# A change to a kernel

A Trainium2 kernel in raw Bass. Each change is traced through the code before it is run; then its result is given, and at the end why.

## The inputs

From the reference program:

~~~python
D_MODEL = 2048
BATCH = 1
SEQ = 256
DEPTH = 1
CHUNK = 64
N_MEM = 256
NORM_EPS = 1e-6
NEG_INF = -1e30
A_HEADS = 8
A_HEAD_DIM = 128
A_WIDTH = A_HEADS * A_HEAD_DIM
A_LEFT_CHUNKS = 8
A_BAND = (A_LEFT_CHUNKS + 1) * CHUNK
REL_CLIP = 128
B_HEADS = 16
B_HEAD_DIM = 64
B_WIDTH = B_HEADS * B_HEAD_DIM
DECAY_LORA = 64
ICLR_LORA = 64
GN_EPS = 64e-5
C_HEADS = 4
C_HEAD_DIM = 256
C_WIDTH = C_HEADS * C_HEAD_DIM
IN_SPLITS = (A_WIDTH,) * 4 + (B_WIDTH,) * 4 + (DECAY_LORA, ICLR_LORA) + (C_WIDTH,) * 2 + (D_MODEL,) * 3
IN_COLS = sum(IN_SPLITS)
BRANCH_WIDTH = D_MODEL // 2
N_BRANCH = 3
ATTN_HEAD_DIM = 128
ATTN_HEADS = BRANCH_WIDTH // ATTN_HEAD_DIM
ATTN_WIDTH = ATTN_HEADS * ATTN_HEAD_DIM
MOBA_BLOCK = 256
MOBA_TOPK = 3
QUERY_CHUNK = 64
GLA_HEADS = 4
GLA_VAL_DIM = BRANCH_WIDTH // GLA_HEADS
GLA_KEY_DIM = GLA_VAL_DIM // 2
GLA_KEY_WIDTH = GLA_HEADS * GLA_KEY_DIM
GLA_VAL_WIDTH = GLA_HEADS * GLA_VAL_DIM
GLA_GATE_RANK = 16
GLA_GATE_TAU = 16.0
GLA_CHUNK = 64
def setup_inputs(seed=0):
    out = dict(first_inputs(seed))
    for name, value in second_inputs(seed + 1).items():
        if name != "x":
            out[name + "_2"] = value
    return out
def setup_inputs(seed=0):
    import zlib
    import numpy as np
    out = dict(_drawn_inputs(seed))
    spreads = {}
    factors = {'a_q_g': 8.0,
     'a_k_g': 7.344,
     'b_mu_w': 29.662,
     'b_k_k': 62.408,
     'b_ln_b': 6.51,
     'mem_norm_g': 8.0,
     'c_q_g': 8.0,
     'c_k_g': 8.0,
     'gla_b_2': 8.0,
     'gla_norm_w_2': 23.996,
     'norm2_w_2': 4.585,
     'final_norm_w_2': 8.481,
     'a_rel_bias': 3.554,
     'b_k_a': 3.817}
    for name, (base, spread) in spreads.items():
        noise = np.random.default_rng([zlib.crc32(name.encode()), seed]).standard_normal(out[name].shape)
        drawn = base * np.exp(spread * noise) if base else spread * noise
        out[name] = jnp.asarray(drawn.astype(out[name].dtype))
    for name, factor in factors.items():
        out[name] = (out[name] * factor).astype(out[name].dtype)
    return out
~~~

## The kernel

This version passes the check below. Parts that the changes do not touch are left out, as marked.

~~~python
from collections import Counter, namedtuple
from contextlib import ExitStack
import numpy as np
import concourse.bass as bass
from concourse import mybir
ALU = mybir.AluOpType
ACT = mybir.ActivationFunctionType
F32 = mybir.dt.float32
F32R = mybir.dt.float32r
U8 = mybir.dt.uint8
AX = mybir.AxisListType.X
P = 128
# ... lines 13 to 17 left out
CHUNK = 64
NC = T // CHUNK
NQ = 2 * NC
# ... lines 21 to 30 left out
LEVELS = 6
# ... lines 32 to 102 left out
STEPS = ([("prod", 4)] + [(f"{s}{l}", q) for l in range(1, LEVELS) for s, q in (("g", 2), ("x", 3))]
         + [(f"{s}{c}", q) for c in range(NC) for s, q in (("w", 2), ("u", 1), ("s", (3, 3, 2, 0)[c]))]
# ... lines 105 to 107 left out
def plan_fill():
    upto, n = {}, 0
    for p in range(-1, KB // 2):
        for step, quarters in FIRST_STEPS if p < 0 else STEPS:
            n += quarters
# ... lines 113 to 117 left out
def build(nc, dram, out):
# ... lines 119 to 125 left out
    with ExitStack() as ctx:
        sem_of = {}
        def sem(name):
            if name not in sem_of:
                sem_of[name] = ctx.enter_context(nc.semaphore(name))
            return sem_of[name]
        def sb(name, shape, dt=F32, where=ctx, align=32):
            return where.enter_context(nc.sbuf_tensor(name, shape, dt, align_bytes=align))
# ... lines 134 to 145 left out
        eye = sb("eye", [P, CHUNK])
        centre = sb("centre", [P, CHUNK])
# ... lines 148 to 150 left out
        m_level = [sb(f"m_level{l}", [P, CHUNK // 2], U8) for l in range(LEVELS)]
        m_level_t = [sb(f"m_level_t{l}", [P, CHUNK // 2], U8) for l in range(LEVELS)]
# ... lines 153 to 186 left out
        v1, v2, at = {}, {}, 0
        for name, rows in ROWS1:
            v1[name], at = at, at + rows
        n_rows1, at = at, 0
# ... lines 191 to 198 left out
        ps = ctx.enter_context(nc.psum_tensor("ps", [P, 4, 512], F32))
        psA, psB, psC, psD = (ps[:, b, :] for b in range(4))
        psAB, psCD = (ps[:, b:b + 2, :].rearrange("p a b -> p (a b)") for b in (0, 2))
        cross = [ps[:, 2 * e:2 * e + 2, :].rearrange("p a b -> p (a b)") for e in range(2)]
# ... lines 203 to 213 left out
        hn = gain[:, 0:48]
        r_z = [area(32, 2, T), area(34, 2, T)]
        lora, r_bo = area(36, T + 1), area(36, 2 * T)
        r_sg, r_kk, r_sq, r_rs = (area(38 + j, T) for j in range(4))
        r_cs, r_cm0, r_e1, r_e2 = (area(42 + 1.015625 * j, NC, CHUNK + 1) for j in range(4))
        r_k, r_r, r_v = area(46.0625, T), area(47.0625, T), area(48.0625, 2 * T)
        r_ar, r_bt, r_kt, r_rk = area(50.0625, NQ, 2 * CHUNK), area(54.0625, 2 * T), area(56.0625, 2 * T), area(58.0625, 2 * T)
        r_cm, r_x, r_xt, r_g = (area(60.0625 + 2 * j, NQ, CHUNK) for j in range(4))
        r_akr, r_arb = area(68.0625, NQ, 2 * CHUNK), area(72.0625, NQ, CHUNK)
        r_vt, r_btt, r_ktt = (area(74.0625 + 2 * j, NQ, CHUNK) for j in range(3))
        r_s = area(80.0625, 2 * (NC - 1), CHUNK)
        r_w, r_u, r_sf = (v.rearrange("p (a b) -> p a b", b=CHUNK) for v in (r_bt, r_kt, r_rs))
        r_dd, r_dsq, r_var = (v[:, :, :].rearrange("p a b -> p (a b)") for v in (r_vt, r_btt, r_ktt))
        r_t = r_dsq
        mg, sig, prod = area(32, 2, D), area(48, UNIT), area(52, UNIT)
        att_s, att_pt, att_t = [area(48, 2, T), area(50, 2, T)], area(52, 2, T), area(54, 2 * T)
        a_bias, a_hankel = [area(64, 2, T), area(66, 2, T)], [area(68, T), area(69, T)]
        ext = area(70, 384)[0:8, :]
        hn_sq = [area(64, UNIT), area(68, UNIT)]
        c_q, c_z = area(72, KB, T), area(56, KB, T)
        sig_c, sig_3 = area(0, 4 * UNIT), area(56, 4 * UNIT)
        mem_rows = [area(16, D), area(64, D)]
        mem_t = [area(4 * q, UNIT) for q in range(4)]
        mem_junk = [area(24, UNIT), area(28, UNIT)]
        mem_hi = [tiles4_of(v, q) for v in (mem_first, y_hi) for q in range(2)]
        c_k, c_v = area(24, KB, T), area(64, 2, BW)
        cq_sq, c_sq = [area(0, UNIT), area(4, UNIT)], [area(48, UNIT), area(52, UNIT)]
        c_bias = area(16, 2, T)
        q_qk = area(0, 2 * 2 * UNIT)
        q_q, q_k, q_v = area(0, KB, T), area(8, KB, T), area(16, 2, BW)
        q_bias, q_dist = [area(32, 2, T), area(34, 2, T)], area(36, 2, T)
        q_h, q_diag = [area(56 + 4 * j, UNIT) for j in range(4)], area(76, T)
        l_q, l_k, l_z = area(24, 4, T), area(28, 4, T), area(72, KB, T)
        l_down, l_up, l_v = area(80, T), area(18, 512), area(56, 2, BW)
        v_raw = [area(0, 3, T), area(3, 3, T)]
        v_cu, v_y, v_t = area(6, T + 2), area(8, KB, T), area(16, T)
        l_kv, l_e1, l_e2, l_qin, l_kin = area(17, T), area(20, T), area(21, T), area(22, T), area(23, T)
        l_exp, l_log, l_cs = area(0, 4 * T), area(12, 4 * T), area(52, 4 * T)
        l_at, l_kt, l_sq = area(64, 2, P), area(65, 2, P), area(66, 2, T)
        l_s = [area(68 + j, T) for j in range(3)]
        l_y = area(48, 2 * T)
        l_rs = area(50, T)
        scale_cols = gain[:, 0:T]
# ... lines 257 to 263 stand in the diff
            return v.unsqueeze(1).to_broadcast([P, n, w])
        block = ctx.enter_context(nc.Block())
        class Seen:
            def __init__(self, eng):
                self.eng, self.n = eng, Counter()
            def need(self, name, k=1):
                self.n[name] += k
                self.eng.wait_ge(sem(name), self.n[name])
            def skip(self, name, k=1):
                self.n[name] += k
        def wait_evacuated(eng, m):
            eng.wait_ge(sem(f"evacuated{m % 2}"), m // 2 + 1)
        def units_of(name):
            m0, body = phases[name]
            return range(first[m0], last_unit(m0 + body - 1) + 1)
        def run(unit, name):
            for n in units_of(name):
                unit(n)
        def filler(unit, names):
            todo = [n for name in names for n in units_of(name)]
            def fill(k=1):
                for _ in range(k):
                    if todo:
                        unit(todo.pop(0))
            fill.drain = lambda: fill(len(todo))
            return fill
        upto = plan_fill()
        def planned(unit):
            todo = list(range(units_of("B1")[0], units_of("gate_b0")[-1] + 1))
            def fill(p, step):
                while todo and todo[0] - first_todo < upto[p, step] // 4:
                    unit(todo.pop(0))
            def drain():
                while todo:
                    unit(todo.pop(0))
            first_todo = todo[0]
            fill.drain = drain
            return fill
        def head_rows(v, half):
            return v[:, 4 * half:4 * half + 4, :].rearrange("p h (t c) -> p t h c", t=2)
        def piece(v, j):
            return v[:, :, 512 * j:512 * j + 512]
        def halves(v):
# ... lines 307 to 398 left out
        def _(pool):
# ... lines 400 to 439 left out
            link(pool.tensor_tensor(eye[:], ident[:, 0:CHUNK], ident[:, CHUNK:P], ALU.add))
            link(pool.tensor_scalar(centre[:], eye[:], -1.0 / 64, None, ALU.add))
            for l in range(LEVELS):
# ... lines 443 to 445 left out
                mask(m_level[l][:], (pairs, ALU.is_lt, -w, pattern, 1), (pairs, ALU.is_lt, -2 * w, pattern, 1))
                mask(m_level_t[l][:], (pairs, ALU.is_lt, 0, pattern, 1), (pairs, ALU.is_lt, -w, pattern, 1))
# ... lines 448 to 452 left out
            pool.memset(r_g[:, :, :], 0.0)
            for z in (r_cm, r_akr):
                pool.memset(z[:, :, :], 0.0)
            pool.memset(r_arb[:, :, :], 0.0).then_inc(sem("masks_ready"), 1)
            for g in range(KB // 2):
                if g:
                    pool.wait_ge(sem("o_done"), g)
                pool.tensor_copy(r_x[:, :, :], each(eye[:], NQ, CHUNK))
                pool.tensor_copy(r_xt[:, :, :], each(eye[:], NQ, CHUNK)).then_inc(sem("inverse_reset"), 1)
# ... lines 462 to 506 left out
        def _(act):
# ... lines 508 to 511 left out
            def hi(n):
# ... lines 513 to 517 left out
                act.activation(in_slot(w_hi, n), w_raw[:, slot, 0:size], ACT.Copy).then_inc(sem("hi_done"), 1)
            def evacuate(m):
# ... lines 520 to 527 left out
                if kind == "lora":
                    act.activation(lora[:, 1:T + 1], g[:, 0:T], ACT.Copy).then_inc(done, 1)
                elif kind == "rwkv":
# ... lines 531 to 537 left out
                    act.activation(r_raw[e][:, 0:3, 1:T + 1], tiles[:, 0:3, :], ACT.Copy)
                    for q in range(3):
                        act.activation(r_d[e][:, q, :], tiles[:, q, :], ACT.Copy, scale=one_minus_mu[:, 8 * q + a:8 * q + a + 1])
                    act.activation(r_z[g % 2][:, e, :], tiles[:, 3, :], ACT.Silu).then_inc(done, 1)
                elif kind == "a_cols":
                    if a in (4, 5):
                        act.wait_ge(sem("scale0_ready"), 1)
                        for t in range(2):
                            ins = act.activation(a_v[:, t, 512 * (a - 4):512 * (a - 3)], g[:, t * 512:(t + 1) * 512], ACT.Copy,
                                                 scale=stat[:, 8 + t:9 + t])
                        ins.then_inc(done, 1)
                    elif a < 4:
                        act.activation(head_rows((a_q, a_k)[a // 2], a % 2), by_head, ACT.Copy).then_inc(done, 1)
                    else:
                        act.activation(a_z[:, 4 * (a - 6):4 * (a - 6) + 4, :], tiles, ACT.Silu).then_inc(done, 1)
                elif kind == "c_cols":
                    if a < 2:
                        act.activation(head_rows(c_q, a), by_head, ACT.Copy).then_inc(done, 1)
                    else:
                        act.activation(c_z[:, 4 * (a - 2):4 * (a - 2) + 4, :], tiles, ACT.Silu).then_inc(done, 1)
                elif kind == "l_cols":
                    if a in (2, 3):
                        act.activation(piece(l_v, a - 2), halves(g), ACT.Copy).then_inc(done, 1)
                    else:
                        dst = {0: l_q[:, :, :], 1: l_k[:, :, :], 4: l_z[:, 0:4, :], 5: l_z[:, 4:8, :]}[a]
                        act.activation(dst, tiles, ACT.Silu if a >= 4 else ACT.Copy).then_inc(done, 1)
                elif kind == "mem":
                    if a >= 2:
                        act.activation(piece(c_v, a - 2), halves(g), ACT.Copy).then_inc(done, 1)
                    else:
                        act.activation(head_rows(c_k, a), by_head, ACT.Copy).then_inc(done, 1)
                elif kind == "gla_down":
                    act.activation(l_down, g[:, 0:T], ACT.Copy).then_inc(done, 1)
                elif kind == "conv":
                    if a >= 2:
                        act.wait_ge(sem("conv_done"), a - 1)
                    act.activation(v_raw[a % 2][:, :, :], tiles[:, 0:3, :], ACT.Copy).then_inc(done, 1)
# ... lines 575 to 580 left out
                elif kind == "q_cols":
                    if a >= 4:
                        act.wait_ge(sem("scale1_ready"), 1)
                        for t in range(2):
                            ins = act.activation(q_v[:, t, 512 * (a - 4):512 * (a - 3)], g[:, t * 512:(t + 1) * 512], ACT.Copy,
                                                 scale=stat[:, 8 + t:9 + t])
                        ins.then_inc(done, 1)
                    else:
                        act.activation(q_qk[:, a * UNIT:(a + 1) * UNIT], g, ACT.Copy).then_inc(done, 1)
# ... lines 590 to 602 left out
            def cross_high(dst):
                seen.need("cross_turned")
                act.activation(dst, cross[(seen.n["cross_turned"] - 1) % 2], ACT.Copy).then_inc(sem("cross_hi"), 1)
# ... lines 606 to 624 left out
            def x_high(j):
                seen.need("cross_turned")
                for c in range(4):
                    k = 4 * j + c
                    ins = act.activation(h_hi[:, k, :], cross[j % 2][:, c * T:(c + 1) * T], ACT.Copy, scale=vec0[:, k:k + 1])
# ... lines 630 to 632 left out
            def x_high_scaled(j):
                act.wait_ge(sem("unit_used"), first[phases["Av"][0] + 1] + 2 * j + 2)
                act.wait_ge(sem("x_scaled"), j + 1)
                act.activation(tiles4(h_hi, j), x_h[j], ACT.Copy).then_inc(sem("x_hi"), 1)
# ... lines 637 to 652 left out
            def heads_norm(srcs, gains, size, bufs, fill, ready=lambda i: None):
# ... lines 654 to 667 left out
                for i, (v, half) in enumerate(halves):
                    act.wait_ge(sem("hn_turned"), n0 + i + 1)
                    for t in range(dt):
                        dst = v[:, 4 * half:4 * half + 4, :].rearrange("p (a b) c -> p a b c", b=dt)[:, :, t, :]
                        turned = cross[i % 2].rearrange("p (a b c) -> p a b c", b=dt, c=T)[:, :, t, :]
                        ins = act.activation(dst, turned, ACT.Copy, scale=g2(gains[i // 2], t))
# ... lines 674 to 677 left out
                for h in range(n_heads + 1):
                    if h < n_heads:
                        g = h0 + h
                        act.wait_ge(sem("max_ready"), g + 1)
                        s = att_s[g % 2]
                        for tt in range(2):
                            k, keys = 2 * (g % 2) + tt, key_range(which, tt)
                            ins = act.activation(s[:, tt, keys], s[:, tt, keys], ACT.Exp, bias=small[:, k:k + 1],
                                                 accum_out=small[:, 4 + k:5 + k])
                        ins.then_inc(sem("exp_done"), 1)
                    if h:
                        split_y(g0=h - 1, dt=dt)
                    fill(fills)
            def split_y(g0, dt):
                seen.need("y_t")
                act.activation(y_hi[:, g0 * dt:g0 * dt + dt, :].rearrange("p a b -> p (a b)"), att_t[:, 0:dt * T],
                               ACT.Copy).then_inc(sem("y_hi"), 1)
            def pair_begin(p):
                g, e = p // 2 - 1, p % 2
                fill(g, f"o{e}")
                act.wait_ge(sem("lora_z"), p + 1)
                act.activation(r_sg, psA[:, 0:T], ACT.Sigmoid, bias=g2("b_w0", p))
                act.activation(r_aa[e], psA[:, T:2 * T], ACT.Sigmoid, bias=g2("b_a0", p)).then_inc(sem("sigmoids"), 1)
                act.wait_ge(sem("kk_ready"), p + 1)
                act.activation(r_sq, r_kk, ACT.Square).then_inc(sem("kk_sq"), 1)
                fill(g, f"kk{e}")
                act.wait_ge(sem("kk_sum"), p + 1)
                root(r_rs, psB[:, 0:T], 0.0)
                if e == 0 and g >= 0:
                    variance(g)
                fill(g, f"var{e}")
                act.wait_ge(sem("mid_ready"), p + 1)
                act.activation(r_e1[:, :, :], r_cm0[:, :, :], ACT.Exp, scale=-KAPPA)
                act.activation(r_e2[:, :, :], r_cm0[:, :, :], ACT.Exp, scale=KAPPA).then_inc(sem("decays"), 1)
                fill(g, f"decays{e}")
            def variance(g):
                act.wait_ge(sem("var_done"), g + 1)
                root(r_var, psC, GN_EPS)
            def pairs_end(g):
                act.wait_ge(sem("rwkv_t"), g + 1)
                act.activation(y_hi[:, 2 * g:2 * g + 2, :].rearrange("p a b -> p (a b)"), r_t, ACT.Copy).then_inc(sem("y_hi"), 1)
            def pairs(g):
# ... lines 720 to 726 stand in the diff
                for c in range(NC):
                    fill(g, f"w{c}")
                act.wait_ge(sem("o_done"), g + 1)
                act.activation(r_dsq, psB, ACT.Square, scale=1.0 / 8)
                act.activation(r_dd, psB, ACT.Copy).then_inc(sem("o_read"), 1)
            act.wait_ge(sem("ident_ready"), 1)
            act.activation(small[:, 27:28], small[:, 26:27], ACT.Sqrt)
            act.wait_ge(sem("g_ready"), 1)
            x_high(0)
            hi(0)
            x_high(1)
            hi(1)
            x_sums(0)
            hi(2)
            x_sums(1)
            v_units = list(units_of("Av"))
            for i, n in enumerate(v_units):
                if i == 15:
                    x_high_scaled(3)
                unit(n)
                if i in (0, 1):
                    x_high(i + 2)
                    x_sums(i + 2)
                if i == 1:
                    row_root()
                if i == 4:
                    act.wait_ge(sem("scale0_spread"), 1)
                    act.activation(x_cols, psA[:, 0:T], ACT.Copy).then_inc(sem("scale0_cols"), 1)
                if i in (10, 12, 14):
                    x_high_scaled(i // 2 - 5)
            fill = filler(unit, ["lora", "B0"])
            fill(5)
            act.wait_ge(sem("lora_shifted"), 1)
            act.activation(lora_x[0:64, :], lora_x[0:64, :], ACT.Tanh).then_inc(sem("lora_ready"), 1)
            fill.drain()
            fill = planned(unit)
            pair_begin(0)
            pair_begin(1)
            for g in range(KB // 2):
                pairs(g)
                if g + 1 < KB // 2:
                    pair_begin(2 * g + 2)
# ... lines 769 to 795 left out
            def mem_high(q):
                act.wait_ge(sem("turn_copied"), 8)
                act.activation(mem_hi[q], mem_t[q], ACT.Copy).then_inc(sem("mem_hi"), 1)
# ... lines 799 to 813 left out
            for n in units_of("Q"):
# ... lines 815 to 819 left out
                if n == first[m0] + 4:
                    act.wait_ge(sem("scale1_spread"), 1)
                    act.activation(scale_cols, psA[:, 0:T], ACT.Copy).then_inc(sem("scale1_cols"), 1)
                if n - first[m0 + 1] in (2, 4, 6, 8):
# ... lines 824 to 826 left out
                    act.activation(tiles4(h_hi, j), q_h[j], ACT.Copy).then_inc(sem("q_hi"), 1)
# ... lines 828 to 833 left out
            for h in range(4):
                ins = act.activation(l_exp[:, h * T:(h + 1) * T], ps[:, h // 2, h % 2 * T:(h % 2 + 1) * T], ACT.Abs, bias=g2("gla_b_2", h))
# ... lines 836 to 851 left out
            for h in range(4):
                fill(6)
                act.wait_ge(sem("gla_o"), h + 1)
                act.activation(l_sq[:, :, :].rearrange("p a b -> p (a b)"), psC, ACT.Square, scale=1.0 / 16).then_inc(sem("gla_sq"), 1)
# ... lines 856 to 859 left out
                root(l_rs, psD[:, 0:T])
                fill(2)
                seen.need("gla_y")
                act.activation(y_hi[:, 2 * h:2 * h + 2, :].rearrange("p a b -> p (a b)"), l_y, ACT.Copy).then_inc(sem("y_hi"), 1)
# ... lines 864 to 867 left out
            for q in range(2):
                act.wait_ge(sem("conv_done"), 4 * q + 4)
                act.activation(y_hi[:, 4 * q:4 * q + 4, :].rearrange("p a b -> p (a b)"),
                               v_y[:, 4 * q:4 * q + 4, :].rearrange("p a b -> p (a b)"), ACT.Copy).then_inc(sem("y_hi"), 1)
# ... lines 872 to 890 left out
            act.activation(xr[:, 1, 0:1536], xr[:, 1, 0:1536], ACT.Copy, scale=stat[:, 9:10]).then_inc(sem("out_head1"), 1)
        @block.vector
        def _(dve):
# ... lines 894 to 1044 left out
            def attention(which, n_heads, dt, biases, z, fill, fills):
# ... lines 1046 to 1049 left out
                def scores(h):
# ... lines 1051 to 1057 left out
                    dve.scalar_tensor_tensor(flat(s), ps[:, 2 + g % 2, seen_keys], scale, flat(biases[h % len(biases)]),
# ... lines 1059 to 1065 left out
                for h in range(n_heads):
# ... lines 1067 to 1081 left out
                    dve.tensor_copy(att_pt[:, :, :].rearrange("p a b -> p (a b)")[:, 0:turned], psA[:, 0:turned])\
# ... lines 1083 to 1086 left out
                    if z is None:
                        dve.tensor_copy(att_t[:, 0:dt * T], psB[:, 0:dt * T]).then_inc(sem("y_t"), 1)
                    else:
                        dve.tensor_tensor(att_t[:, 0:dt * T], psB[:, 0:dt * T], zz, ALU.mult).then_inc(sem("y_t"), 1)
# ... lines 1091 to 1096 left out
            two = lambda v: v.rearrange("p (a b) -> p a b", b=CHUNK)
            def pair_begin(p):
# ... lines 1099 to 1101 left out
                v, rk, bt, kt = (w[:, e * T:(e + 1) * T] for w in (r_v, r_rk, r_bt, r_kt))
                ar = r_ar[:, e * NC:(e + 1) * NC, :]
# ... lines 1104 to 1111 left out
                for c in range(NC):
# ... lines 1113 to 1115 left out
                dve.tensor_tensor(r_cm0[:, :, :], r_cs[:, :, :],
                                  r_cs[:, :, CHUNK // 2:CHUNK // 2 + 1].to_broadcast([P, NC, CHUNK + 1]), ALU.subtract)\
                    .then_inc(sem("mid_ready"), 1)
                fill(g, f"mean{e}")
                link(dve.tensor_scalar(af, r_aa[e], g2("b_k_a", p), one_minus_ka[:, p:p + 1], ALU.mult, ALU.add))
                link(dve.tensor_tensor(o2, r_k, af, ALU.mult))
                link(dve.scalar_tensor_tensor(rk, r_r, g2("b_r_k", p), o2, ALU.mult, ALU.mult))
                fill(g, f"kk{e}")
                if e and g >= 0:
                    seen.skip("root_ready")
                inverse_root(r_rs, 1e-12)
                link(dve.tensor_tensor(r_kk, r_kk, r_rs, ALU.mult))
                link(dve.tensor_tensor(r_aa[e], r_kk, r_aa[e], ALU.mult))
                fill(g, f"var{e}")
                dve.wait_ge(sem("decays"), p + 1)
                dve.scalar_tensor_tensor(ar[:, :, 0:CHUNK], two(r_kk), -1.0, r_e1[:, :, 0:CHUNK], ALU.mult, ALU.mult)
                dve.tensor_tensor(ar[:, :, CHUNK:2 * CHUNK], two(r_r), r_e1[:, :, 1:CHUNK + 1], ALU.mult)
                dve.tensor_tensor(two(bt), two(r_aa[e]), r_e2[:, :, 1:CHUNK + 1], ALU.mult).then_inc(sem("ab_ready"), 1)
                dve.tensor_tensor(two(kt), two(o2), r_e2[:, :, 1:CHUNK + 1], ALU.mult)
                dve.tensor_tensor(small[:, 16 + 3 * e:19 + 3 * e], r_e1[:, 0:3, CHUNK], r_e2[:, 1:4, 0], ALU.mult)\
                    .then_inc(sem("kr_ready"), 1)
                dve.wait_ge(sem("kr_ready"), p + 1)
                fill(g, f"decays{e}")
            both = lambda v: v.rearrange("p (a b) -> p a b", b=2 * CHUNK)
            of_pairs = lambda v: v[:, :, :].rearrange("p (e c) b -> p e c b", e=2)
            def root_half(j):
                link(dve.reciprocal(r_var[:, j * T:(j + 1) * T], r_var[:, j * T:(j + 1) * T]))
            def scaled_outputs(g):
                dve.wait_ge(sem("o_read"), g + 1)
                link(dve.tensor_tensor(r_dd, r_dd, r_var, ALU.mult))
            def gated_outputs(g):
                for e in range(2):
                    p, part = 2 * g + e, r_dd[:, e * T:(e + 1) * T]
                    ins = dve.tensor_scalar(part, part, g2("b_ln_w", p), g2("b_ln_b", p), ALU.mult, ALU.add)
                link(ins)
                link(dve.tensor_tensor(r_dd, r_dd, r_bo, ALU.add))
                dve.tensor_tensor(r_t, r_dd, r_z[g % 2][:, :, :].rearrange("p a b -> p (a b)"), ALU.mult).then_inc(sem("rwkv_t"), 1)
            def low_outputs(g):
                low_y(y_hi[:, 2 * g:2 * g + 2, :], y_lo[:, 2 * g:2 * g + 2, :], r_t, 2)
            def pairs(g):
                if g == 0:
                    dve.wait_ge(sem("masks_ready"), 1)
                dve.wait_ge(sem("inverse_reset"), g + 1)
                dve.wait_ge(sem("prod_b"), g + 1)
# ... lines 1160 to 1166 stand in the diff
                dve.wait_ge(sem("prod_k"), g + 1)
                dve.copy_predicated(r_akr[:, :, :], each(m_upper[:], NQ, 2 * CHUNK), both(psCD)).then_inc(sem("k_read"), 1)
# ... lines 1169 to 1177 stand in the diff
                    if l == 2 and g:
                        root_half(1)
                        scaled_outputs(g - 1)
                    if l == 3 and g:
# ... lines 1182 to 1188 stand in the diff
                        dve.wait_ge(sem("b_turned"), g + 1)
# ... lines 1190 to 1196 stand in the diff
                    dve.wait_ge(sem("w_done"), NC * g + c + 1)
                    dve.tensor_copy(of_pairs(r_w)[:, :, c, :], two(psA[:, 0:2 * CHUNK])).then_inc(sem("w_read"), 1)
                    if c == 0:
                        dve.tensor_copy(of_pairs(r_ktt)[:, :, 0:NC - 1, :],
                                        psA[:, 2 * CHUNK:].rearrange("p (e c b) -> p e c b", e=2, b=CHUNK))\
                            .then_inc(sem("k_copied"), 1)
                    dve.wait_ge(sem("u_done"), NC * g + c + 1)
                    dve.tensor_copy(of_pairs(r_u)[:, :, c, :], two(psC[:, 0:2 * CHUNK])).then_inc(sem("u_read"), 1)
                    if c < NC - 1:
                        dve.wait_ge(sem("s_done"), 3 * g + c + 1)
                        for e in range(2):
                            scale, src = small[:, 16 + 3 * e + c:17 + 3 * e + c], psD[:, e * CHUNK:(e + 1) * CHUNK]
                            if c == 0:
                                ins = dve.tensor_scalar(r_s[:, 3 * e, :], src, scale, None, ALU.mult)
                            else:
                                ins = dve.scalar_tensor_tensor(r_s[:, 3 * e + c, :], src, scale, r_sf[:, 2 * e + c - 1, :],
                                                               ALU.mult, ALU.add)
                        ins.then_inc(sem("s_read"), 1)
                        if c < NC - 2:
                            dve.wait_ge(sem("s_read"), 3 * g + c + 1)
                            for e in range(2):
                                ins = dve.tensor_scalar(r_sf[:, 2 * e + c, :], r_s[:, 3 * e + c, :],
                                                        small[:, 17 + 3 * e + c:18 + 3 * e + c], None, ALU.mult)
                            link(ins)
                    fill(g, f"s{c}")
                dve.wait_ge(sem("bonus_done"), g + 1)
                dve.tensor_tensor(r_bo, psD, r_v, ALU.mult).then_inc(sem("bonus_read"), 1)
                dve.wait_ge(sem("bonus_read"), g + 1)
            dve.wait_ge(sem("g_turned"), 1)
            dve.tensor_copy(vec0[:, :], gp[:, 1, 0:KD]).then_inc(sem("g_ready"), 1)
            dve.wait_ge(sem("g_ready"), 1)
            x_low(0)
            lo(0)
            x_low(1)
            lo(1)
            lo(2)
            v_units = list(units_of("Av"))
            for i, n in enumerate(v_units):
                if i == 15:
                    x_low_scaled(3)
                unit(n)
                if i in (0, 1):
# ... lines 1239 to 1248 left out
            dve.tensor_copy(vec1[:, 0:n_rows1], psC[:, 0:n_rows1])
            link(dve.tensor_copy(vec2[:, 0:n_rows2], psC[:, P:P + n_rows2]))
# ... lines 1251 to 1300 left out
            for q in range(4):
                if q:
                    fill(1)
                for g in range(2):
                    seen.need("turned")
                    src = ps[:, (seen.n["turned"] - 1) % 2, :]
# ... lines 1307 to 1352 left out
            for h in range(4):
                ins = dve.tensor_scalar(l_log[:, h * T:(h + 1) * T], ps[:, h // 2, h % 2 * T:(h % 2 + 1) * T], g2("gla_b_2", h), 0.0, ALU.add, ALU.min)
# ... lines 1355 to 1376 left out
            for h in range(4):
# ... lines 1378 to 1381 left out
                dve.copy_predicated(l_at[:, :, :], each(m_gla[:], 2, P), psB[:, 0:T].rearrange("p (a b) -> p a b", b=P))
                dve.tensor_copy(l_kt[:, :, :].rearrange("p a b -> p (a b)"), psB[:, T:2 * T]).then_inc(sem("gla_a_read"), 1)
                for c in range(3):
                    dve.wait_ge(sem("gla_kv"), 3 * h + c + 1)
                    src = psA[:, T:2 * T] if c % 2 == 0 else psD[:, T:2 * T]
# ... lines 1387 to 1396 left out
                for e in range(2):
                    ins = dve.scalar_tensor_tensor(l_y[:, e * T:(e + 1) * T], psC[:, e * T:(e + 1) * T],
# ... lines 1399 to 1449 left out
        def _(pe):
# ... lines 1451 to 1548 left out
            def turn(batches):
                for tiles in batches:
                    if pe_n["turn"] >= 2:
                        pe.wait_ge(sem("turn_copied"), pe_n["turn"] - 1)
                    bank = ps[:, pe_n["turn"] % 2, :]
# ... lines 1554 to 1570 left out
                                               v[:, 4 * half + j, t * P:(t + 1) * P], ident[:])
                    ins.then_inc(sem("hn_turned"), 1)
                    fill(each_turn)
            def attention(which, n_heads, dt, q, k, v, fill, fills):
                h0 = HEAD0[which]
                def scores(h):
                    g = h0 + h
                    if g >= 2:
                        pe.wait_ge(sem("scores_read"), g - 1)
                    for tt in range(2):
                        keys = key_range(which, tt)
                        for d in range(dt):
                            ins = pe.matmul(ps[:, 2 + g % 2, tt * T + keys.start:tt * T + keys.stop],
                                            q[:, h * dt + d, tt * P:(tt + 1) * P], k[:, h * dt + d, 0:keys.stop - keys.start],
                                            start=(d == 0), stop=(d == dt - 1))
                    ins.then_inc(sem("scores_done"), 1)
                turned = [(0, 0, 0), (0, 1, P), (1, 1, T)] if which != "c" else \
                    [(kt, tt, kt * T + tt * P) for tt in range(2) for kt in range(2)]
                pt = att_pt[:, :, :].rearrange("p a b -> p (a b)")
                scores(0)
                for h in range(n_heads):
                    g = h0 + h
                    if h + 1 < n_heads:
                        scores(h + 1)
                    fill(fills // 2)
                    pe.wait_ge(sem("p_ready"), g + 1)
                    if g:
                        pe.wait_ge(sem("pt_copied"), g)
                    for kt, tt, at in turned:
                        key = key_range(which, tt).start + kt * P
                        ins = pe.transpose(psA[:, at:at + P], att_s[g % 2][:, tt, key:key + P], ident[:])
                    ins.then_inc(sem("p_turned"), 1)
                    fill(fills - fills // 2)
                    pe.wait_ge(sem("pt_copied"), g + 1)
                    if h:
                        pe.wait_ge(sem("y_t"), HEAD0[which] + h)
                    for d in range(dt):
                        for kt in range(2):
                            at = (h * dt + d) * P
                            t0 = P if kt and which != "c" else 0
                            ins = pe.matmul(psB[:, d * T + t0:(d + 1) * T], v[:, kt, at:at + P], pt[:, kt * T:(kt + 1) * T - t0],
                                            start=(kt == 0), stop=(kt == 1), skip_group_check=True)
# ... lines 1613 to 1618 stand in the diff
                        ins = pe.matmul(out[hh], left[hh], right[hh], start=(i == 0), stop=(i == len(terms) - 1))
                return ins
            def pair_begin(p):
                g, e = p // 2 - 1, p % 2
                cols = slice(p * P, (p + 1) * P)
                if e:
                    pe.wait_ge(sem("sigmoids"), p)
                pe.matmul(psA[:, 0:T], w2a2[:, 0, cols], lora_x[:, :], start=True, stop=True)
                pe.matmul(psA[:, T:2 * T], w2a2[:, 1, cols], lora_x[:, :], start=True, stop=True).then_inc(sem("lora_z"), 1)
                fill(g, f"o{e}")
                if e == 0 and g >= 0:
                    variance(g)
                fill(g, f"mean{e}")
                pe.wait_ge(sem("kk_sq"), p + 1)
                pe.matmul(psB[:, 0:T], blk[:], r_sq, start=True, stop=True).then_inc(sem("kk_sum"), 1)
                fill(g, f"decays{e}")
            def variance(g):
                pe.wait_ge(sem("o_read"), g + 1)
                pe.matmul(psC, blk[:], r_dsq, start=True, stop=True).then_inc(sem("var_done"), 1)
            def pairs(g):
                each_chunk = [(e, c, NC * e + c) for e in range(2) for c in range(NC)]
                pe.wait_ge(sem("ab_ready"), 2 * g + 2)
                for e, c, q in each_chunk:
                    ins = on_heads(psAB[:, 2 * q * CHUNK:2 * (q + 1) * CHUNK], (r_bt[:, chunk(q)], r_ar[:, q, :]))
# ... lines 1643 to 1648 stand in the diff
                    n = g * (LEVELS - 1) + l
                    if l == 1:
# ... lines 1651 to 1658 stand in the diff
                        for e, c, q in each_chunk:
                            ins = on_heads(psCD[:, 2 * q * CHUNK:2 * (q + 1) * CHUNK], (r_kt[:, chunk(q)], r_ar[:, q, :]))
# ... lines 1661 to 1683 stand in the diff
                for c in range(NC):
                    if c:
                        pe.wait_ge(sem("s_read"), 3 * g + c)
                    else:
                        for e in range(2):
                            for j in range(NC - 1):
                                on_heads(psA[:, chunk(2 + (NC - 1) * e + j)], (r_kt[:, chunk(NC * e + j)], eye[:, :]))
                    for e in range(2):
                        q = NC * e + c
                        state = [(r_ar[:, q, 0:CHUNK], r_s[:, 3 * e + c - 1, :])] if c else []
                        ins = on_heads(psA[:, chunk(e)], (r_akr[:, q, 0:CHUNK], r_vt[:, q, :]), *state)
                    ins.then_inc(sem("w_done"), 1)
                    fill(g, f"w{c}")
                    pe.wait_ge(sem("w_read"), NC * g + c + 1)
                    if c == 0:
                        pe.wait_ge(sem("x_ready"), (g + 1) * (LEVELS - 1))
                    for e in range(2):
                        q = NC * e + c
                        ins = on_heads(psC[:, chunk(e)], (r_xt[:, q, :], r_w[:, q, :]))
                    ins.then_inc(sem("u_done"), 1)
                    fill(g, f"u{c}")
                    pe.wait_ge(sem("u_read"), NC * g + c + 1)
                    if c == 0:
                        pe.wait_ge(sem("k_copied"), g + 1)
                    if c < NC - 1:
                        for e in range(2):
                            q = NC * e + c
                            ins = on_heads(psD[:, chunk(e)], (r_btt[:, q, :], r_u[:, q, :]), (r_ktt[:, q, :], r_vt[:, q, :]))
                        ins.then_inc(sem("s_done"), 1)
                    else:
                        pe.matmul(psD, blk[:], r_rk, start=True, stop=True).then_inc(sem("bonus_done"), 1)
                    for e in range(2):
                        q = NC * e + c
                        rt, rk = r_ar[:, q, CHUNK:2 * CHUNK], r_akr[:, q, CHUNK:2 * CHUNK]
                        state = [(r_s[:, 3 * e + c - 1, :], rt)] if c else []
                        ins = on_heads(psB[:, chunk(q)], (r_vt[:, q, :], rk), (r_u[:, q, :], r_arb[:, q, :]), *state)
                    fill(g, f"s{c}")
                ins.then_inc(sem("o_done"), 1)
            pe.wait_ge(sem("ident_ready"), 1)
            pe.wait_ge(sem("g_landed"), 16)
            pe.transpose(gp[:, 1, 0:KD], rows0[0:KD, :], ident[0:KD, 0:KD]).then_inc(sem("g_turned"), 1)
            turn_x(0)
            turn_x(1)
            for i, n in enumerate(units_of("Av")):
# ... lines 1728 to 1730 left out
                if i == 4:
# ... lines 1732 to 1734 left out
                    pe.matmul(psA[:, 0:T], ones[:], x_diag, start=True, stop=True).then_inc(sem("scale0_spread"), 1)
                if i == 8:
                    pe.wait_ge(sem("rows_landed"), 16 * N_ROW_DMAS)
                    pe.transpose(psC[:, 0:n_rows1], rows1[0:n_rows1, :], ident[0:n_rows1, 0:n_rows1])
                    pe.transpose(psC[:, P:P + n_rows2], rows2[0:n_rows2, :], ident[0:n_rows2, 0:n_rows2]).then_inc(sem("vec_turned"), 1)
# ... lines 1740 to 1786 left out
            for n in units_of("Q"):
# ... lines 1788 to 1790 left out
                if n == first[m0] + 4:
                    pe.wait_ge(sem("cross_lo"), CROSS["norm1_w_2"] + 4)
                    pe.wait_ge(sem("scale1_diag"), 1)
                    pe.matmul(psA[:, 0:T], ones[:], q_diag, start=True, stop=True).then_inc(sem("scale1_spread"), 1)
# ... lines 1795 to 1804 left out
            for h in range(4):
                ins = pe.matmul(ps[:, h // 2, h % 2 * T:(h % 2 + 1) * T], l_up[0:16, h * P:(h + 1) * P], l_down[0:16, :], start=True, stop=True)
# ... lines 1807 to 1809 left out
            for h in range(4):
                pe.wait_ge(sem("gla_in"), h + 1)
                for tt in range(2):
                    pe.matmul(psB[:, tt * P:(tt + 1) * P], l_kin[:, tt * P:(tt + 1) * P], l_qin[:, tt * P:(tt + 1) * P],
                              start=True, stop=True)
                for tt in range(2):
                    ins = pe.transpose(psB[:, T + tt * P:T + (tt + 1) * P], l_kin[:, tt * P:(tt + 1) * P], ident[:])
# ... lines 1817 to 1821 left out
                def kv(c):
                    half = slice(64 * (c % 2), 64 * (c % 2) + 64)
                    pe.matmul((psA if c % 2 == 0 else psD)[:, T:2 * T], l_kt[half, c // 2, :], l_v[half, c // 2, h * T:(h + 1) * T],
# ... lines 1825 to 1827 left out
                for e in range(2):
                    for tt in range(2):
                        at = h * T + e * P
                        pe.matmul(psC[:, e * T + tt * P:e * T + (tt + 1) * P], l_v[:, tt, at:at + P], l_at[:, tt, :],
# ... lines 1832 to 1837 left out
                for e in range(2):
                    for c in range(1, 4):
                        ins = pe.matmul(psC[:, e * T + 64 * c:e * T + 64 * c + 64], l_s[c - 1][:, e * P:(e + 1) * P],
# ... lines 1841 to 1844 left out
                for e in range(2):
                    ins = pe.matmul(psD[:, 0:T], ones[:], l_sq[:, e, :], start=(e == 0), stop=(e == 1))
# ... lines 1847 to 1875 left out
~~~

## The check

Each version is built for the chip and then run in the instruction-level simulator with its race detector on. The run must end, and the outputs must be finite and agree with the reference within bounds. A version can fail by a data race, a semaphore race, a deadlock, NaN or inf, wrong values, a read of memory that it has not written, or a refusal by the build. The simulator fills memory that was never written with NaN and refuses most reads of bytes that still belong to an earlier tile. The race detector takes semaphore waits and drains, with what follows from them, as order. Queue order serves between TensorE's matmuls and transposes, except in the row-tile case below; on another engine it does not order a compute instruction's write after an earlier compute instruction's read, whatever the distance. It also counts as data races, when nothing orders them, two engines on one PSUM bank and 32-partition quadrant, reads included; two matmuls from different row tiles of one tiling mode into one bank and quadrant; and two Pool instructions in which different Q7 cores both read or both write the same 16 partitions, the cores being counted from each operand's start partition. A wait on an engine's compute instruction covers its earlier compute instructions. Most reads of SBUF or PSUM bytes last written under another tensor's name are refused, padding included.

## Change 1, to the kernel above

~~~diff
--- before.py
+++ after.py
@@ -257,7 +257,13 @@
         def one_of_pair(v, l, e):
             return v[:, :, :].rearrange("p a (b e w) -> p a b e w", e=2, w=1 << l)[:, :, :, e, :]
         def packed(v, l):
-            return v[:, 0:NQ * CHUNK // 2].rearrange("p (a b w) -> p a b w", a=NQ, w=1 << l)
+            return v.rearrange("p (a b w) -> p a b w", b=CHUNK // (2 << l), w=1 << l)
+        def two_banks(b, l):
+            return ps[:, b:b + 2, 0:NC * CHUNK // 2].rearrange("p e (a b w) -> p e a b w", a=NC, w=1 << l)
+        def by_pair(v):
+            return v.rearrange("p (e a) b w -> p e a b w", e=2)
+        def swapped(q):
+            return (q + NC) % NQ
         def level_mask(v, l):
             return v[:].rearrange("p (b w) -> p b w", w=1 << l).unsqueeze(1).to_broadcast([P, NQ, CHUNK // (2 << l), 1 << l])
         def each(v, n, w):
@@ -720,7 +726,7 @@
                 fill(g, "prod")
                 for l in range(1, LEVELS):
                     act.wait_ge(sem("g_done"), g * (LEVELS - 1) + l)
-                    act.activation(one_of_pair(r_g, l, 1), packed(psB, l), ACT.Copy).then_inc(sem("g_read"), 1)
+                    act.activation(by_pair(one_of_pair(r_g, l, 1)), two_banks(0, l), ACT.Copy).then_inc(sem("g_read"), 1)
                     if l == 4 and g:
                         pairs_end(g - 1)
                     fill(g, f"g{l}")
@@ -1160,7 +1166,7 @@
                 dve.copy_predicated(one_of_pair(r_xt, 0, 1), level_mask(m_level_t[0], 0), one_of_pair(both(psAB)[:, :, 0:CHUNK], 0, 1))
                 dve.wait_ge(sem("prod_ab"), g + 1)
                 dve.copy_predicated(r_cm[:, :, :], each(m_strict[:], NQ, CHUNK), two(psC))
-                dve.copy_predicated(one_of_pair(r_x, 0, 0), level_mask(m_level[0], 0), one_of_pair(two(psC), 0, 0))
+                dve.copy_predicated(one_of_pair(r_x, 0, 0), level_mask(m_level[0], 0), one_of_pair(two(psCD[:, 256:768]), 0, 0))
                 dve.copy_predicated(r_arb[:, :, :], each(m_upper[:, CHUNK:2 * CHUNK], NQ, CHUNK), both(psAB)[:, :, CHUNK:2 * CHUNK])\
                     .then_inc(sem("ab_read"), 1)
                 fill(g, "prod")
@@ -1169,9 +1175,9 @@
                 for l in range(1, LEVELS):
                     n = g * (LEVELS - 1) + l
                     dve.wait_ge(sem("xg_done"), n)
-                    ins = dve.copy_predicated(one_of_pair(r_xt, l, 1), level_mask(m_level_t[l], l), packed(psC, l))
+                    ins = dve.copy_predicated(by_pair(one_of_pair(r_xt, l, 1)), by_pair(level_mask(m_level_t[l], l)), two_banks(2, l))
                     if l < LEVELS - 1:
-                        ins = dve.copy_predicated(one_of_pair(r_x, l, 0), level_mask(m_level[l], l), packed(psD, l))
+                        ins = dve.copy_predicated(one_of_pair(r_x, l, 0), level_mask(m_level[l], l), packed(psD[:, 256:512], l))
                     ins.then_inc(sem("x_ready"), 1)
                     if l == 1 and g:
                         root_half(0)
@@ -1182,7 +1188,7 @@
                         gated_outputs(g - 1)
                     if l == 4:
                         dve.wait_ge(sem("v_turned"), g + 1)
-                        dve.tensor_copy(r_vt[:, :, :], two(psA)).then_inc(sem("v_copied"), 1)
+                        dve.tensor_copy(r_vt[:, :, :], two(psAB[:, 128:640])).then_inc(sem("v_copied"), 1)
                         if g:
                             low_outputs(g - 1)
                     if l == 5:
@@ -1190,7 +1196,7 @@
                         if g:
                             dve.wait_ge(sem("y_lo"), 2 * g)
                         dve.tensor_copy(of_pairs(r_btt)[:, :, 0:NC - 1, :],
-                                        psA[:, 0:2 * (NC - 1) * CHUNK].rearrange("p (e c b) -> p e c b", e=2, b=CHUNK))\
+                                        psA[:, 128:512].rearrange("p (e c b) -> p e c b", e=2, b=CHUNK))\
                             .then_inc(sem("b_copied"), 1)
                     fill(g, f"x{l}")
                 for c in range(NC):
@@ -1613,6 +1619,14 @@
                     ins.then_inc(sem("pv_done"), 1)
             heads = [slice(0, 64), slice(64, 128)]
             chunk = lambda c: slice(c * CHUNK, (c + 1) * CHUNK)
+            def on_pairs(quarters, product):
+                for c in range(NC):
+                    for q, crossed in quarters(c):
+                        out, left, right = product(q)
+                        for hh in range(2):
+                            ins = pe.matmul(out[heads[hh ^ crossed]], left[heads[hh]], right[heads[hh]], start=True, stop=True)
+                return ins
+            both_ways = lambda c: [(c, 1), (NC + c, 0)]
             def on_heads(out, *terms):
                 for i, (left, right) in enumerate(terms):
                     for hh in heads:
@@ -1643,6 +1657,7 @@
                 ins.then_inc(sem("prod_b"), 1)
                 for e, c, q in each_chunk:
                     ins = on_heads(psC[:, chunk(q)], (r_ar[:, q, 0:CHUNK], r_bt[:, chunk(q)]))
+                ins = on_pairs(lambda c: [(c, 1)], lambda q: (psD[:, chunk(q)], r_ar[:, q, 0:CHUNK], r_bt[:, chunk(q)]))
                 ins.then_inc(sem("prod_ab"), 1)
                 fill(g, "prod")
                 for l in range(1, LEVELS):
@@ -1651,8 +1666,7 @@
                         pe.wait_ge(sem("ab_read"), g + 1)
                     else:
                         pe.wait_ge(sem("x_ready"), n - 1)
-                    for e, c, q in each_chunk:
-                        ins = on_heads(packed(psB, l)[:, q], (r_cm[:, q, :], one_of_pair(r_xt, l, 1)[:, q]))
+                    ins = on_pairs(both_ways, lambda q: (two_banks(0, l)[:, q // NC, q % NC], r_cm[:, q, :], one_of_pair(r_xt, l, 1)[:, q]))
                     ins.then_inc(sem("g_done"), 1)
                     if l == 1:
                         pe.wait_ge(sem("kr_ready"), 2 * g + 2)
@@ -1661,23 +1675,22 @@
                         ins.then_inc(sem("prod_k"), 1)
                     if l == 4:
                         for e, c, q in each_chunk:
-                            ins = on_heads(psA[:, chunk(q)], (r_v[:, chunk(q)], centre[:, :]))
+                            ins = on_heads(psAB[:, 128 + q * CHUNK:128 + (q + 1) * CHUNK], (r_v[:, chunk(q)], centre[:, :]))
                         ins.then_inc(sem("v_turned"), 1)
                     if l == 5:
                         pe.wait_ge(sem("v_copied"), g + 1)
                         for e, c, q in each_chunk:
                             if c < NC - 1:
-                                ins = on_heads(psA[:, chunk((NC - 1) * e + c)], (r_bt[:, chunk(q)], eye[:, :]))
+                                ins = on_heads(psA[:, chunk(2 + (NC - 1) * e + c)], (r_bt[:, chunk(q)], eye[:, :]))
                         ins.then_inc(sem("b_turned"), 1)
                     fill(g, f"g{l}")
                     pe.wait_ge(sem("g_read"), n)
                     if l == 1:
                         pe.wait_ge(sem("k_read"), g + 1)
-                    for e, c, q in each_chunk:
-                        ins = on_heads(packed(psC, l)[:, q], (r_x[:, q, :], one_of_pair(r_g, l, 1)[:, q]))
+                    ins = on_pairs(both_ways, lambda q: (two_banks(2, l)[:, q // NC, q % NC], r_x[:, swapped(q), :], one_of_pair(r_g, l, 1)[:, q]))
                     if l < LEVELS - 1:
                         for e, c, q in each_chunk:
-                            ins = on_heads(packed(psD, l)[:, q], (r_g[:, q, :], one_of_pair(r_x, l, 0)[:, q]))
+                            ins = on_heads(packed(psD[:, 256:512], l)[:, swapped(q)], (r_g[:, q, :], one_of_pair(r_x, l, 0)[:, swapped(q)]))
                     ins.then_inc(sem("xg_done"), 1)
                     fill(g, f"x{l}")
                 pe.wait_ge(sem("b_copied"), g + 1)
~~~

### Trace

1. Hunks in order.
 - Hunk 1: `packed` now infers its a dimension; `two_banks`, `by_pair` and `swapped` are new. `two_banks(b, l)` is columns 0 to 127 of banks b and b+1.
 - Hunk 2, ScalarE: the `r_g` copy reads `two_banks(0, l)` (psA and psB) instead of psB alone.
 - Hunk 3, VectorE: the level-0 `r_x` source moves from psC to `psCD[:, 256:768]`.
 - Hunk 4, VectorE: the `r_xt` source is `two_banks(2, l)`, the `r_x` source is `psD[:, 256:512]`.
 - Hunks 5 and 6, VectorE: the `r_vt` source is `psAB[:, 128:640]`, the `r_btt` source is `psA[:, 128:512]`.
 - Hunk 7, TensorE: `on_pairs` and `both_ways`, with outputs on the other head's partitions when crossed.
 - Hunk 8: an extra crossed product into psD, with `prod_ab` on its last matmul.
 - Hunks 9 and 10: the g products go to psA/psB, v to `psAB` from 128, b to psA from 128, the x products to psC/psD. No semaphore is added or removed.

2. Sizes. T is 256, so NC = 4 and NQ = 8. `two_banks` takes NC * CHUNK // 2 = 128 columns in each bank. At l = 1, b = 16 and w = 2, so a = 128 / 32 = 4, which agrees. `packed(psD[:, 256:512], l)` gives a = 256 / 32 = 8, agreeing with the `level_mask` shape. `psCD[:, 256:768]` is 512 columns: psC 256 to 511 (straight q = 4 to 7), then psD 0 to 255 (crossed q = 0 to 3).

3. Is the data layout consistent? Slot s of `r_x` holds pair `swapped(s)`: slots 0 to 3 hold q = 4 to 7 straight, and slots 4 to 7 hold q = 0 to 3 with heads exchanged. The initial `r_x` is `eye` in every slot, symmetric in the heads. For q = 0 the g product is crossed, so `r_g[:, 0]` has its heads exchanged. The next product uses `r_x[:, swapped(0)]` = slot 4, also exchanged, and is crossed again, so the result returns to straight for `r_xt`. For q = 4 slot 0 is used and all is straight. The `r_x` update pairs `r_g[:, q]` with slot `swapped(q)` without crossing and writes the same slot. For q = 3, slot 7: same. The last level skips the `r_x` update, as before. The values agree, given level masks alike for both heads, whose maker is partly left out.

4. Is psD written and free at the new product? For group g the PE waits `ab_ready` at 2 * g + 2. VectorE makes that increment in `pair_begin(2g+1)`, after its own wait on `bonus_read` of group g - 1, so the old `psD` read is over. VectorE waits `prod_ab`, carried by the last crossed matmul, before reading `psCD[:, 256:768]`. Closed. Units preceding g = 0 are partly left out.

5. Do crossed and straight products of one `on_pairs` call meet? In g, bank 0 gets only crossed outputs: row tile 0 to partitions 64 to 127, row tile 1 to partitions 0 to 63. Bank 1 gets only straight ones. So each bank and quadrant is written by one row tile there. In x, psC is crossed and psD straight, and the `r_x` product into psD 256 to 511 is straight too. Closed inside the call.

6. Transitions at l = 1. psA goes from straight (`prod_b`) to crossed. Between stands `pe.wait_ge(sem("ab_read"), g + 1)`, and VectorE reads psAB only after the `prod_b` wait, so that is ordered. The straight `prod_k` into psD follows the crossed product with the same wait between. psC's crossed x product follows `k_read`. Closed.

7. A middle trip, l = 2, g = 0, n = 2. The PE waits `x_ready` 1, writes psA and psB, increments `g_done` to 2, waits `g_read` 2, and writes psC and psD. At l = 3 it does the same with 3. ScalarE has read psA and psB before the PE returns to them. Closed.

8. l = 4, g = 0, n = 4. The PE emits the g products, crossed into psA columns 0 to 127, then `ins.then_inc(sem("g_done"), 1)` brings `g_done` to 4. The very next block is `if l == 4:` with `on_heads(psAB[:, 128 + q * CHUNK:...], (r_v[:, chunk(q)], centre[:, :]))`. For q = 0 to 5 this lies in psA columns 128 to 511; for q = 6 and 7 in psB columns 0 to 127. Does anything wait on ScalarE before these writes? `pe.wait_ge(sem("g_read"), n)` comes only after this block and after `fill(g, f"g{l}")`. The `l == 1` waits do not run here.

9. What does ScalarE do then? It waits `g_done` for g * 5 + 4 and reads `two_banks(0, l)`, columns 0 to 127 of psA and psB, over all 128 partitions. The PE may be writing psA columns 128 to 511 of those partitions at that time. The Trainium skill's PSUM page says engines collide by bank and 32-partition quadrant, and that disjoint columns do not help. Formerly g was in psB and v in psA, which kept the two apart.

10. One overlap is more than a bank conflict. For q = 6, `128 + 6 * 64` = 512, so its output is psB columns 0 to 63, and q = 7 takes 64 to 127. These are the columns of the g products of pairs 4 to 7 that ScalarE has yet to copy into `r_g`. The write can come before the read, so it is a true race on the same bytes as well, and wrong values could follow.

11. Are the v writes also unordered against the g writes? Crossed g in psA reached partitions 0 to 63 from row tile 1; straight v reaches them from row tile 0. No wait separates them, and the Trainium skill's PSUM page says software must order different row tiles in one bank. A second race at the same place.

12. l = 5. The PE waits `v_copied`, a VectorE event of l = 4, then writes psA 128 to 511 with b, while ScalarE reads g of l = 5 from psA columns 0 to 127. `v_copied` does not cover that read. The same bank conflict again. VectorE's `r_vt` copy at l = 4 waits only `v_turned` on the visible lines and may also read psA while ScalarE reads it.

13. Build legality. The ScalarE and VectorE views now have four free dimensions. The mask's e and a both have step 0, and b and w are contiguous, so they could fold to fewer; whether the builder folds them is not shown. Matmul outputs such as `two_banks(0, l)[:, q // NC, q % NC]` are 32 contiguous columns in one bank. The Trainium skill gives no firm refusal here, so this remains a smaller risk ahead of the simulator.

14. Weighing. The head-exchange algebra holds, and the l = 1 to 3 transitions are ordered. The fault met first is at l = 4 of group 0: TensorE writes psA and psB straight after `g_done`, with ScalarE's read of both banks not awaited, and with row tiles crossing in psA. The missing order holds on every schedule, so the race detector is expected to report a data race. A refusal of the four-dimensional views is the main alternative.

Verdict before the run: it fails with a data race (chance of passing: 3 in 100).

### Result

The version failed with a data race.

~~~text
PsumBankConflict: PSUM bank conflict (core 0): PE WRITE(ps) and the earlier PE WRITE(ps) both use PSUM bank 4, partitions 0-31, and nothing orders them: the earlier instruction is PE instruction #1162 and engine PE is only synchronized with PE instructions through #1130. PSUM collision: two Tensor Engine matmuls from different row tiles (stationary operands at SBUF partitions 64 and 0, tiling mode 64x64) write the same PSUM bank quadrant (partitions 0-63 and 0-63) without ordering. The PE array runs different row tiles of one tiling mode concurrently; on trn2 this is NRT error 1004 (PSUM_COLLISION) at 4 or more fp32 columns per matmul and silently wrong sums at 1-2 columns.
Prior Instruction I-11179 :  PE Matmult out=[dt.float32@ps_set+96:[[2048, 64], [1, 32]]] in=[dt.float32@arena_set+1352928:[[20880, 64], [32, 2], [1, 16]], dt.float32@arena_set+1351888:[[20880, 64], [1, 64]]] start_tensor_calc=True stop_tensor_calc=True tile_size=(64, 64) tile_position=(64, 0) 
Current Instruction I-11182 :  PE Matmult out=[dt.float32@ps_set+128:[[2048, 64], [1, 64]]] in=[dt.float32@centre_set:[[64, 64], [1, 64]], dt.float32@arena_set+12304:[[20880, 64], [1, 64]]] start_tensor_calc=True stop_tensor_calc=True tile_size=(64, 64) tile_position=(0, 0) 
~~~

## Trying a fix

Step 11's race: I-11179 (ps+96, tile position 64, w = 16) is the crossed g product of q = 3; I-11182 (ps+128, `centre`) is the first v product. Both l = 4 and l = 5 need `g_read` before these writes. Unlisted: g at l = 5 precedes the `v_copied` wait.

~~~diff
--- before.py
+++ after.py
@@ -1667,4 +1667,6 @@
                     else:
                         pe.wait_ge(sem("x_ready"), n - 1)
+                    if l == 5:
+                        pe.wait_ge(sem("v_copied"), g + 1)
                     ins = on_pairs(both_ways, lambda q: (two_banks(0, l)[:, q // NC, q % NC], r_cm[:, q, :], one_of_pair(r_xt, l, 1)[:, q]))
                     ins.then_inc(sem("g_done"), 1)
@@ -1675,9 +1677,10 @@
                         ins.then_inc(sem("prod_k"), 1)
                     if l == 4:
+                        pe.wait_ge(sem("g_read"), n)
                         for e, c, q in each_chunk:
                             ins = on_heads(psAB[:, 128 + q * CHUNK:128 + (q + 1) * CHUNK], (r_v[:, chunk(q)], centre[:, :]))
                         ins.then_inc(sem("v_turned"), 1)
                     if l == 5:
-                        pe.wait_ge(sem("v_copied"), g + 1)
+                        pe.wait_ge(sem("g_read"), n)
                         for e, c, q in each_chunk:
                             if c < NC - 1:
~~~

`g_read` at n follows `g_done`, hence all crossed g writes and ScalarE's read of both banks, before v or b is written. `v_copied` now precedes g at l = 5, so v in psB 0 to 127 is read before it is overwritten. Neither wait needs later TensorE work, so no deadlock is seen. The head exchange is still unproven by a finished run, and left-out lines may hide another reader. Chance of passing: 87 in 100.

The patched version passed the check.

The pass confirms that these waits remove the reported pair and that no other fault shows; it was not run on a chip. The patch cures the fault: no v or b write starts before ScalarE's copy of that level's g has finished, and g at l = 5 waits for the `r_vt` copy. It gives up those overlaps and keeps the layout. The later `g_read` wait is redundant at l = 4 and 5. No wait was tested alone.

## Why change 1 failed

The message and the Trainium skill's PSUM page give the rule: different row tiles of one tiling mode that write one bank and quadrant must be ordered by software, even at disjoint columns. Before the change g had psB, v and b had psA, and each of these products stayed on its own head's partitions.

A chip could be hit too, if the matmuls overlap in time: the page measured error 1004 at 4 or more fp32 columns, and these write 32 and 64.

The trace in hindsight. The forecast was right. Step 11 decided it. The ScalarE race of steps 8 to 10, ranked beside it in step 14, is also in the code but was not reported; the patched version does not have it, nor step 12's b against ScalarE.

Step 12 is false in "waits only `v_turned` on the visible lines": `dve.wait_ge(sem("xg_done"), n)` precedes it, and PE reaches that increment only after `g_read` 4. The trace also missed that step 11's kind of race stands at l = 5: crossed g and straight b write psA from different row tiles, and `v_copied` does not cover the g products of l = 5. The patch's `g_read` wait orders them.

Another hazard that the trace missed is at l = 5 of group 0: PE needed only `x_ready` 4, issued before the `r_vt` copy, to write g into psA and psB, and ScalarE's l = 5 read could then also meet that copy.

Step 13's doubt is settled: the unchanged views build. The pass bears out step 3's head exchange as well. Step 4 leaned partly on left-out units.

To carry over. When two results come to share a bank, also list who still has to read the earlier one.
